# A change to a kernel

A Trainium2 kernel in raw Bass. Each change is traced through the code before it is run; then its result is given, and at the end why.

## The inputs

From the reference program:

~~~python
D_MODEL = 1024
BATCH = 1
SEQ = 512
DEPTH = 2
DEC_BATCH = 8
DEC_SEQ = 4
PAST_LEN = 2048
PAGE_SIZE = 128
HEAD_DIM = 64
NSA_W = D_MODEL // 2
GM_W = D_MODEL // 4
POOL_W = D_MODEL // 4
MIX_W = NSA_W + GM_W + POOL_W
N_HEADS = NSA_W // HEAD_DIM
N_KV_HEADS = 2
GROUP = N_HEADS // N_KV_HEADS
CMP_STRIDE = 16
CMP_LEN = 2 * CMP_STRIDE
CMP_HID = HEAD_DIM
SLC_BLOCK = 64
SLC_TOPK = 16
WINDOW = 512
WIN_QB = 128
SLC_QC = 32
FORCE_SCORE = 1.0e4
ROPE_THETA = 10000.0
SCALE = HEAD_DIM ** -0.5
GM_HEADS = GM_W // HEAD_DIM
GM_CHUNK = 128
POOL_GROUPS = 4
POOL_GW = POOL_W // POOL_GROUPS
POOL_WINDOWS = (2, 4, 8, 16)
POOL_HIST = max(POOL_WINDOWS) - 1
D_FF = 256 * ((8 * D_MODEL // 3 + 255) // 256)
ALPHA = (2 * DEPTH) ** 0.25
BETA = (8 * DEPTH) ** -0.25
LN_EPS = 1e-5
Q_W = N_HEADS * HEAD_DIM
KV_W = 2 * N_KV_HEADS * HEAD_DIM
GATE_W = 3 * N_HEADS
N_IN = SPLITS[-1] + POOL_W
kernel_name = 'nsa_gmlp_pool_hybrid_step'
~~~

The reference program's inputs, by name, type and shape:

~~~text
x_prompt: float32 [1, 512, 1024]
x_sample: float32 [8, 4, 1024]
cache_kv_cmp: float32 [2, 160, 128, 2, 2, 64]
cache_kv_slc: float32 [2, 160, 128, 2, 2, 64]
state_kv_win: float32 [2, 8, 512, 2, 2, 64]
state_pool: float32 [2, 8, 15, 256]
page_table: int32 [8, 16]
ln_g: float32 [2, 3, 1024]
ln_b: float32 [2, 3, 1024]
ffn_w_in: float32 [2, 2, 1024, 5632]
ffn_w_out: float32 [2, 2, 2816, 1024]
w_in: float32 [2, 1024, 2072]
w_o: float32 [2, 1024, 1024]
cmp_pe: float32 [2, 2, 32, 64]
cmp_w1: float32 [2, 2, 32, 64, 64]
cmp_w2: float32 [2, 2, 64, 64]
gm_ln_g: float32 [2, 256]
gm_ln_b: float32 [2, 256]
gm_ws: float32 [2, 4, 128, 128]
gm_b: float32 [2, 4, 128]
pool_w: float32 [2, 4, 64, 64]
pool_scale: float32 [2, 256]
~~~

## The kernel

This version passes the check below. Parts that the changes do not touch are left out, as marked.

~~~python
import numpy as np
import concourse.bass as bass
from concourse import mybir
from contextlib import ExitStack
F32 = mybir.dt.float32
FR = mybir.dt.float32r
BF16 = mybir.dt.bfloat16
I32 = mybir.dt.int32
ACT = mybir.ActivationFunctionType
ALU = mybir.AluOpType
X = mybir.AxisListType.X
ds = bass.ds
P = 128
DEPTH, D, DFF = 2, 1024, 2816
TP, B, TS = 512, 8, 4
NS = B * TS
T = TP + NS
TH = T // 2
KD, KF = D // P, DFF // P
# ... lines 20 to 23 left out
CW, NCH = 352, 6
PJW = CW * NCH
C_KV, C_GT, C_U, C_V, C_P = 512, 1280, 1304, 1560, 1816
NT = TP // P
ROWS = [P] * NT + [NS]
# ... lines 29 to 46 left out
NC_S, NC_P = PAST // 16 - 1, TP // 16 - 1
NTOP = 13
WINS = (2, 4, 8, 16)
NWI, NWO, NCR = 50, 22, 18
NW0 = NWI // 2 - 2
# ... lines 52 to 57 stand in the diff
_at = 0
for _n, _w in (("cos", 5 * 32), ("sin", 5 * 32), ("ident", P), ("ones", P), ("cadd", 4 * 31),
               ("wadd", TS), ("nadd", 2 * NS), ("headm", 24), ("selmap", 32), ("band", 4 * 143), ("band0", 4 * 16),
               ("bandh", 4 * 32), ("bandn", 4 * 32), ("tril", P), ("trils", 32), ("idx", 30), ("eps", 1)):
    CONST[_n] = (_at, _w)
# ... lines 63 to 66 left out
for _n, _w in (("ln", 48), ("gmgb", 512), ("ws", 512), ("gmb", 4), ("wss", 128), ("gmbs", 4), ("pw", 256),
# ... lines 68 to 71 left out
def at(l, per_layer, n):
    return l * per_layer + n
def loads_0(l, s):
    return at(l, NW0, s // 2 + 1 - (s > 2) - (s > KF + 8))
def tile_of(u):
    return NT - 1 - u // 16
def step(l, steps, name):
    return at(l, len(steps), steps.index(name) + 1)
def build(nc, x_in, wi, wo, cmp_t, slc_k, slc_v, win_k, win_v, win_rows, hist_rows, table, par, consts, tri,
# ... lines 81 to 83 left out
    sem = lambda n: ctx.enter_context(nc.semaphore(n))
    with ctx:
        x = sb("x", [P, KD, T])
        N_R, N_Q, N_K, N_C = KD * T, 4 * TP, 2 * TP, 2 * 4096
        at_m = -(-nc.sbuf_base // 32) * 32
        N_KC, N_VC = B * NC_S, B * P
        AT_KC = N_R + N_Q + N_K + N_C + P - NS
        M = sb("M", [P, AT_KC + max(N_KC + N_VC, 4 * T)])
# ... lines 92 to 97 left out
        H = sb("H", [P, KF * T])
# ... lines 99 to 101 left out
        XS = N_R + N_Q + N_K + N_C - 2 * KD * T
        kcT = M[:, AT_KC:AT_KC + N_KC].rearrange("p (b n) -> p b n", b=B)
        vc = M[:, AT_KC + N_KC:AT_KC + N_KC + N_VC].rearrange("p (b n) -> p b n", b=B)
        over = nc.alloc_sbuf_tensor_at
        wi_hi = over("wi_hi", [P, 2, 16, P], FR, offset=at_m)
        wo_hi = [over("wo_hi%d" % p, [P, KF * P], FR, offset=at_m + 4 * (XS - (p + 1) * KF * P)) for p in range(2)]
        KH = (4, 6, KF)
        h_hi = [over("h_hi%d" % n, [P, b - a, T], FR, offset=at_m + 4 * o)
                for n, (a, b, o) in enumerate(((0, KH[0], AT_KC), (KH[0], KH[1], 0), (KH[1], KH[2], XS)))]
        h_lo = over("h_lo", [P, KF, T], FR, offset=at_h)
# ... lines 112 to 117 stand in the diff
        xs_flat = over("xs", [P, 2 * KD * T + P - NS], FR, offset=at_m + 4 * XS)
        xs = xs_flat[:, 0:2 * KD * T].rearrange("p (a k t) -> p a k t", a=2, k=KD)
        Qblk = sb("Qblk", [P, B, 2, TS, 4])
        hidb = sb("hidb", [HD, 4, 2, P])
        Z = sb("Z", [P, 3264])
# ... lines 123 to 128 left out
        PS = ctx.enter_context(nc.psum_tensor("PS", [P, 8, 512], F32))
        cat = R[:, :].rearrange("p (k t) -> p k t", k=KD)
        h = H[:, :].rearrange("p (k t) -> p k t", k=KF)
        pj = H[:, 0:5 * PJW].rearrange("p (t c) -> p t c", t=5)
# ... lines 133 to 136 left out
        sil = Z[:, 0:2 * T].rearrange("p (a h t) -> p a h t", a=2, h=2)
        sq = Z[:, 0:T]
        mu, rs = Z[:, 2 * T:3 * T], Z[:, 3 * T:4 * T]
        ysum, qsum = Z[:, 4 * T:5 * T], Z[:, 5 * T:6 * T]
        WOF = WO[:, :, :].rearrange("p a n -> p (a n)")
        pbuf = WOF[:, 0:3 * TP].rearrange("p (a n) -> p a n", a=3)
# ... lines 143 to 146 left out
        ptbuf = WOF[:, 3 * TP:7 * TP].rearrange("p (a c n) -> p a c n", a=2, c=NT)
# ... lines 148 to 168 left out
        pooled = Z[:, 0:2 * T].rearrange("p (a t) -> p a t", a=2)
# ... lines 170 to 192 left out
        wi_done, wo_done, cr_freed = sem("wi_done"), sem("wo_done"), sem("cr_freed")
        sil_ready, gu_freed = sem("sil_ready"), sem("gu_freed")
        y_ready, y_added, sq_ready = sem("y_ready"), sem("y_added"), sem("sq_ready")
        sums_ready, stats_ready, var_ready, std_ready = (sem("sums_ready"), sem("stats_ready"), sem("var_ready"),
# ... lines 197 to 202 stand in the diff
        pe_ready, peb_ready = sem("pe_ready"), sem("peb_ready")
        cm_ready, cm_freed, hp_ready, hid_ready = sem("cm_ready"), sem("cm_freed"), sem("hp_ready"), sem("hid_ready")
        w2_ready, kc_ready = sem("w2_ready"), sem("kc_ready")
        sm_pe, sm_dve, sm_act, sm_toact = sem("sm_pe"), sem("sm_dve"), sem("sm_act"), sem("sm_toact")
# ... lines 207 to 223 left out
        x_split, first_split = sem("x_split"), sem("first_split")
        half_ready, hi_ready, wo_early = sem("half_ready"), sem("hi_ready"), sem("wo_early")
        waited = sem("waited")
        def own(eng):
            eng.sem_inc(waited, 1)
        block = ctx.enter_context(nc.Block())
        @block.sync
        def _(sp):
            def load_wi(l, s, p):
                sp.wait_ge(wi_done, at(l, NWI, s + 1))
                sp.dma_start(WI[:, p, :, :], wi[ds(l * NWI + s, 1), :, :].rearrange("o p (k n) -> p (o k) n", k=16)
                             ).then_inc(wi_full[p], 16)
            def load_third(l, s):
                sp.dma_start(third_raw, wi[ds(l * NWI + s, 1), :, :].rearrange("o p (k n) -> p (o k) n", k=16)
                             ).then_inc(third_full, 16)
            def load_wo(l, s, p):
                sp.wait_ge(wo_done, at(l, NWO, s + 1))
                sp.dma_start(WO[:, p, :], wo[ds(l * NWO + s, 1), :, :].rearrange("o p n -> p (o n)")
# ... lines 242 to 267 left out
            sp.dma_start(x[:, :, TH:T], x_in[:, :, TH:T]).then_inc(x_late, 16)
# ... lines 269 to 275 left out
            with sp.Fori(0, DEPTH) as l:
# ... lines 277 to 293 left out
                sp.wait_ge(wo_done, at(l, NWO, KD + NCH + 2))
# ... lines 295 to 319 left out
                for n in range(2):
                    sp.dma_start(WO[:, 1, n * HALF:(n + 1) * HALF],
                                 wo[ds(l * NWO + NWO - 1, 1), :, n * HALF:(n + 1) * HALF].rearrange("o p n -> p (o n)")
# ... lines 323 to 328 left out
            for a in range(2):
                sp.wait_ge(x_ready, NX * DEPTH - 2 * KD + KD * (a + 1) + 1)
# ... lines 331 to 336 left out
        def _(pool):
# ... lines 338 to 340 left out
            pool.drain()
            nc.gpsimd.tensor_tensor(xs_flat[:, 2 * KD * T:2 * KD * T + P - NS], pad, pad, ALU.subtract)
            pool.drain().then_inc(set_up, 1)
            def low_wo(n, p):
                pool.wait_ge(wo_rounded, n)
                nc.gpsimd.tensor_tensor(wo_lo[:, p, :], WO[:, p, :], wo_hi[p][:, :].bitcast(F32),
                                        ALU.subtract).then_inc(wo_split, 1)
            def load_groups(l, first, src, a):
                for h in range(2):
                    pool.wait_ge(cr_freed, at(l, NCR, first + 1 + 2 * a + h))
                    own(pool)
                    with pool.Fori(2, 4) as j:
                        pages = nc.values_load_multi_w_load_instructions(
                            pt_sb[0:1, ds(4 * NPG * a + NPG * j + LOT * h, LOT)], engines=[mybir.EngineType.Pool],
                            min_val=0, max_val=NPHYS - 1)[1]
                        for n, page in enumerate(pages):
                            pool.dma_start(CR[:, h, ds((LOT * j + n) * P, P)],
                                           src[ds(l * NPHYS + page, 1), :, :].rearrange("o p n -> p (o n)")
                                           ).then_inc(cr_late[h], 16)
            pool.wait_ge(tab_loaded, 16)
            own(pool)
            with pool.Fori(0, DEPTH) as l:
# ... lines 363 to 372 stand in the diff
                lw = lambda t, n: t[ds(l, 1)].rearrange(n)
                pool.dma_start(lw(o_pool_p, "o s n -> (o s) n"), pj[P - 15:P, NT - 1, C_P:C_P + 256]).then_inc(stored, 16)
                load_groups(l, B, slc_k, 0)
                ops = lw(o_pool_s, "o b s n -> (o b) s n")
                pool.dma_start(ops[:, 0:11, :], lw(hist_rows, "o b s n -> (o b) s n")[:, 4:15, :]).then_inc(stored, 16)
                pool.dma_start(lw(o_pool_s, "o b s n -> (o b) s n")[:, 11:15, :],
                               pj[0:NS, NT, C_P:C_P + 256]).then_inc(stored, 16)
# ... lines 380 to 383 left out
                for i, (op, os) in enumerate(((o_cmp_p, o_cmp_s), (o_slc_p, o_slc_s), (o_win_p, None))):
                    c0 = C_KV + 256 * i
                    pool.dma_start(op[ds(l, 1)].rearrange("o (t p) n -> p (o t) n", p=P),
                                   pj[:, 0:NT, c0:c0 + 256]).then_inc(stored, 16)
                    if os is not None:
                        pool.dma_start(lw(os, "o s n -> (o s) n"), pj[0:NS, NT, c0:c0 + 256]).then_inc(stored, 16)
                    else:
                        pool.dma_start(ows[:, 508:512, :], pj[0:NS, NT, c0:c0 + 256]).then_inc(stored, 16)
                pool.wait_ge(gv_ready, at(l, 1, 1))
                own(pool)
                pool.dma_start(lw(o_gv, "o s n -> (o s) n"), pj[0:NS, NT, C_V:C_V + 256]).then_inc(stored, 16)
# ... lines 395 to 401 left out
                low_wo(at(l, NWR, NCH + 1), 0)
                with pool.Fori(1, KD // 2 - 1) as i:
                    for p in range(2):
                        low_wo(at(l, NWR, NCH + p + 1) + 2 * i, p)
# ... lines 406 to 408 left out
        def _(pe):
            def mm(out, lhsT, rhs, start, stop):
                return nc.tensor.matmul(out, lhsT, rhs, start=start, stop=stop, skip_group_check=True)
            def three(out, ws, xk, first, last):
# ... lines 413 to 415 left out
            def half(l, p, a, ws, x_at=None, between=None):
                for k in range(KD):
                    if x_at is not None:
                        pe.wait_ge(x_split, at(l, NX, x_at + KD * a + k + 1))
# ... lines 420 to 427 left out
            def first_half(l, f, x_at, between=None):
                pe.wait_ge(first_split, at(l, 2, f + 1))
                pe.wait_ge(gu_freed, at(l, 44, 22 * f + 1))
                own(pe)
                half(l, 0, 0, w_first, x_at, between)
            def ffn_in(l, f, x_at):
                def item(n, p, low=None):
                    ws = (wi_hi[:, p, :, :], wi_lo[:, p, :, :] if low is None else low)
                    pe.wait_ge(wi_split, at(l, 2 * (KF - 1), (KF - 1) * f) + n)
                    pe.wait_ge(gu_freed, at(l, 44, 22 * f + 1) + n)
# ... lines 438 to 448 left out
                pe.wait_ge(gu_freed, at(l, 44, 22 * f + 2))
# ... lines 450 to 459 left out
            def ffn_out_3(l, bo):
# ... lines 461 to 468 left out
                def begin(i, p, halves=False, first=False):
                    if first and p == 0:
                        pe.wait_ge(wo_split, at(l, NWR - 3, NCH - 2 + 1))
                    elif first:
                        pe.wait_ge(wo_early, at(l, 3, 3))
                    elif not halves:
                        pe.wait_ge(wo_split, at(l, NWR - 3, NCH - 2 + p) + 2 * i)
                    pe.wait_ge(y_added, at(l, NY, y0 + p + 1) + 2 * i)
# ... lines 477 to 485 left out
                def last_pair():
# ... lines 487 to 497 left out
                    pe.drain().then_inc(wo_done, 2)
# ... lines 499 to 504 left out
            def ffn_out(l, f, bo, beside):
                y0 = Y_AT[0]
                pe.wait_ge(gu_freed, at(l, 44, 22 * (f + 1) + 2))
                own(pe)
                def product(p, k, a):
                    return mm(PS[:, 2 * p + a, 0:TH], WO[:, p, k * P:(k + 1) * P],
                              h[:, k, a * TH:(a + 1) * TH], k == 0, k == KF - 1)
                def begin(i, p):
                    pe.wait_ge(wo_full[p], 16 * (at(l, NWO // 2 - p, bo // 2 + 1) + i))
                    pe.wait_ge(y_added, at(l, NY, y0 + p + 1) + 2 * i)
                    own(pe)
                def item(i, p, first=False):
# ... lines 517 to 519 left out
                    for k in range(KF):
                        for a in range(2):
                            last = product(p, k, a)
# ... lines 523 to 526 left out
                def last_item(i, p):
                    begin(i, p)
                    beside(i, p, 0)
                    for a in range(2):
                        for k in range(KF):
                            last = product(p, k, a)
# ... lines 533 to 537 left out
                    pe.drain().then_inc(wo_done, 1)
# ... lines 539 to 542 left out
                        item(i, p)
                item(KD // 2 - 1, 0)
                last_item(KD // 2 - 1, 1)
            def ln_stats(l, s, a):
                pe.wait_ge(sums_ready, at(l, 6, 2 * s + a + 1))
# ... lines 548 to 554 stand in the diff
                                 k == 0, k == KD - 1)
                def chunk(i, p, first=False):
                    if first:
                        pe.wait_ge(wo_early, at(l, 3, 2))
# ... lines 559 to 573 stand in the diff
                            last = product(0, t, k)
                            if k == KD - 1:
# ... lines 576 to 588 stand in the diff
                    pe.wait_ge(tr_freed, at(l, 10, u + 1))
                    if u >= 8:
                        own(pe)
                    bank = PS[:, 5 + u % 2, :]
                    if u < 8:
                        for t in range(NT):
                            if u < 4:
                                src = pj[:, t, u * P:(u + 1) * P]
                            else:
                                c0 = (C_KV + 256, C_KV + 512, C_KV, C_KV + 128)[u - 4]
                                src = pj[:, t, c0:c0 + P]
                            last = nc.tensor.transpose(bank[:, t * P:(t + 1) * P], src, ident)
                    elif u == 8:
                        for g in range(4):
                            last = nc.tensor.transpose(bank[:, g * NS:(g + 1) * NS], pj[0:NS, NT, g * P:(g + 1) * P],
                                                       ident[0:NS, 0:NS])
                    else:
                        for i in range(2):
                            last = nc.tensor.transpose(bank[:, i * NS:(i + 1) * NS],
                                                       pj[0:NS, NT, C_KV + 256 * (i + 1):C_KV + 256 * (i + 1) + P],
                                                       ident[0:NS, 0:NS])
                    last.then_inc(tr_ready, 1)
            def hidden(v, prompt=False):
                for j in range(8):
                    for kv in range(2 if prompt else 1):
# ... lines 614 to 620 left out
                        last = mm(out, w1[:, 8 * (v % 2) + j, :], src, j == 0 and kv == 0, j == 7)
                last.then_inc(cm_ready, 1)
            def compressed(base, v, n):
                c, hb = v % 2, hidb[:, 2 + v % 2, :, :]
                pe.wait_ge(hid_ready, base + v + 2)
                pe.wait_ge(kc_ready, base + v + 1)
# ... lines 627 to 633 left out
            def compress_pe(l):
                pe.wait_ge(wi_full[0], 16 * loads_0(l, KF))
                pe.wait_ge(par_loaded, 16 * at(l, 1, 1))
                pe.wait_ge(gu_freed, at(l, 44, 22 + 2))
# ... lines 638 to 645 left out
            def compress_beside(l):
                def beside(i, p, after):
# ... lines 648 to 650 left out
                    for v in (2 * p, 2 * p + 1):
                        if after:
                            compressed(base, v, NC_S)
                        else:
                            pe.wait_ge(cm_freed, base + v + 1)
                            hidden(v)
                    if not after:
                        pe.drain().then_inc(cr_freed, 1)
                return beside
            def compress_prompt(l):
                base = at(l, 18, 16)
                pe.wait_ge(tr_freed, at(l, 10, 10 + 2))
                for v in range(2):
                    pe.wait_ge(cm_freed, base + v + 1)
# ... lines 665 to 702 left out
            def win_scores(l):
# ... lines 704 to 715 left out
                pe.drain().then_inc(cr_freed, 1)
# ... lines 717 to 726 left out
            def win_values(l):
# ... lines 728 to 739 left out
                pe.drain().then_inc(cr_freed, 1)
            def slc_scores(l, n):
# ... lines 742 to 754 left out
                pe.drain().then_inc(cr_freed, 1)
# ... lines 756 to 770 left out
            def slc_values(l, n):
# ... lines 772 to 785 left out
                pe.drain().then_inc(cr_freed, 1)
# ... lines 787 to 792 left out
            def give_back(l):
                pe.wait_ge(sm_dve, step(l, DVE_STEPS, "outputs_taken"))
                pe.wait_ge(o_freed, at(l, 16, 16))
                pe.drain().then_inc(wi_done, 2)
            def prompt_compressed(l):
                pe.wait_ge(kc_ready, at(l, 18, 18 + 2))
# ... lines 799 to 823 left out
            def prompt_attention(l, pieces):
                def unit(u):
                    return tile_of(u), u // 4 % 4, u // 2 % 2, u % 2
                def scores(u):
# ... lines 828 to 833 left out
                    mm(PS[:, u % 2, n - P:n], TRI[:, 1, :], TRI[:, 0, :], False, True).then_inc(sc_ready, 1)
# ... lines 835 to 916 left out
            def mixer_out(l):
# ... lines 918 to 920 left out
                def begin(n, q):
                    pe.wait_ge(y_added, at(l, NY, Y_AT[1] + 2 * n + q + 1))
                    own(pe)
                for n in range(KD // 2 - 1):
# ... lines 925 to 933 left out
                    pe.drain().then_inc(wi_done, 1)
# ... lines 935 to 945 left out
                pe.drain().then_inc(wi_done, 1)
# ... lines 947 to 988 left out
        def _(act):
            def af(out, in_, func, **kw):
                return nc.scalar.activation(out, in_, func, **kw)
            def round_wi(l, bi, p, i):
                act.wait_ge(wi_full[p], 16 * ((at(l, NWI // 2, bi // 2 + 1) if p else loads_0(l, bi + 4) - 2) + i))
                af(wi_hi[:, p, :, :], WI[:, p, :, :], ACT.Copy).then_inc(wi_rounded, 1)
            def round_wo(l, bo, p, i):
                act.wait_ge(wo_full[p], 16 * (at(l, NWO // 2 - p, bo // 2 + 1) + i))
                af(wo_hi[p][:, :], WO[:, p, :], ACT.Copy).then_inc(wo_rounded, 1)
            def round_first(l, bi):
                act.wait_ge(wi_full[0], 16 * loads_0(l, bi))
                af(wi_first[:, :, :], WI[:, 0, :, :], ACT.Copy).then_inc(wi_rounded, 1)
            def round_third(l, f):
                act.wait_ge(third_full, 16 * at(l, 2, f + 1))
                af(wi_hi[:, 0, :, :], third_raw, ACT.Copy).then_inc(wi_rounded, 1)
            def ffn_in(l, f, bi):
                def silu(i, p):
                    act.wait_ge(wi_done, at(l, NWI, (KF + 6) * f + p + 3) + 2 * i)
                    act.wait_ge(gu_freed, at(l, 44, 22 * f + p + 1) + 2 * i)
                    af(sil[:, p, :, :], PS[:, 4 * p:4 * p + 2, 0:TH], ACT.Silu).then_inc(sil_ready, 1)
# ... lines 1009 to 1021 left out
            def round_pair(l, k):
                n = (k >= KH[0]) + (k >= KH[1])
                o = k - (0, KH[0], KH[1])[n]
                act.wait_ge(gu_freed, at(l, 44, KF + k + 2 + 2))
                af(h_hi[n][:, o:o + 2, :], h[:, k:k + 2, :], ACT.Copy).then_inc(h_rounded, 1)
# ... lines 1027 to 1031 left out
            def round_wm(l, n):
                act.wait_ge(wi_full[n % 2], 16 * (at(l, NWI // 2, (KF + 2) // 2 + 1 + n // 2) if n % 2
                                                  else loads_0(l, KF + 2 + n)))
                af(wm_hi[:, n % 2, :, :], WI[:, n % 2, :, :], ACT.Copy).then_inc(wm_rounded, 1)
            def mixer_out(l):
                for k in range(KD):
                    act.wait_ge(ct_done, at(l, 3, min(max(k - 2, 1), 3)))
                    af(xs[:, 0, k, :], cat[:, k, :], ACT.Copy).then_inc(cat_rounded, 1)
                round_wm(l, 1)
                for k in range(KD - 2):
                    act.wait_ge(y_added, at(l, NY, Y_AT[1] + k + 3))
                    af(sq, x[:, k, :], ACT.Square).then_inc(sq_ready, 1)
                    if k in (1, 3):
                        round_wm(l, k // 2 + 2)
            def square_half(l, s, n, k, a):
                act.wait_ge(y_added, at(l, NY, Y_AT[s] + n + 3))
                af(sq[:, a * TH:(a + 1) * TH], x[:, k, a * TH:(a + 1) * TH], ACT.Square).then_inc(sq_ready, 1)
            def squares_3(l):
                def square(i, p):
                    act.wait_ge(y_added, at(l, NY, Y_AT[2] + p + 3) + 2 * i)
                    af(sq, x[:, ds(2 * i + p, 1), :].rearrange("p o t -> p (o t)"), ACT.Square).then_inc(sq_ready, 1)
# ... lines 1053 to 1059 left out
                for n in range(2):
                    act.wait_ge(end_full[n], 16 * at(l, 1, 1))
                    s = slice(n * HALF, (n + 1) * HALF)
                    af(wo_hi[1][:, s], WO[:, 1, s], ACT.Copy).then_inc(end_rounded, 1)
            def squares(l, beside):
                def square(i, p):
                    beside(i, p)
                    act.wait_ge(y_added, at(l, NY, Y_AT[0] + p + 3) + 2 * i)
                    af(sq, x[:, ds(2 * i + p, 1), :].rearrange("p o t -> p (o t)"), ACT.Square).then_inc(sq_ready, 1)
# ... lines 1069 to 1073 left out
            def deviation(l, s, a):
                act.wait_ge(var_ready, at(l, 6, 2 * s + a + 1))
                r = rs[:, a * TH:(a + 1) * TH]
                af(r, r, ACT.Sqrt, bias=cst("eps")).then_inc(std_ready, 1)
                act.wait_ge(par_loaded, 16 * at(l, 1, 1))
            def rounded(l, s, a, k):
                act.wait_ge(xn_ready, at(l, NX, 2 * KD * s + KD * a + k + 1))
                sl = slice(a * TH, (a + 1) * TH)
                af(xs[:, 0, k, sl], x[:, k, sl], ACT.Identity, bias=lnp[:, s, 1, k:k + 1]).then_inc(hi_ready, 1)
            def shifted(l, s, a, k):
                act.wait_ge(x_split, at(l, NX, 2 * KD * (s + 1) + KD * a + k + 1))
                xk = x[:, k, a * TH:(a + 1) * TH]
                af(xk, xk, ACT.Identity, bias=lnp[:, s, 1, k:k + 1]).then_inc(x_ready, 1)
            def ln(l, s):
# ... lines 1088 to 1123 left out
                if s == 1:
                    round_third(l, 1)
                for k in range(3, KD):
                    shifted(l, s, 1, k)
                if s == 2:
# ... lines 1129 to 1138 stand in the diff
                        take(i, p)
# ... lines 1140 to 1145 stand in the diff
                for r, ts in ((P, slice(0, NT)), (NS, slice(NT, 5))):
                    last = af(pj[0:r, ts, C_U:C_U + 512], pj[0:r, ts, C_U:C_U + 512], ACT.Gelu_apprx_tanh)
                last.then_inc(acts_done, 1)
            def gelu(base, v, n):
                act.wait_ge(hp_ready, base + v + 1)
                act.wait_ge(w2_ready, base + v + 1)
                af(hidb[:, 2 + v % 2, :, 0:n], hidb[:, 0, :, 0:n], ACT.Gelu_apprx_tanh,
                   bias=peb[:, v % 2:v % 2 + 1]).then_inc(hid_ready, 1)
            def compress_pe(l):
                act.wait_ge(pe_ready, at(l, 1, 1))
                af(peb[:, :], PS[0:HD, 7, 0:2], ACT.Copy)
                act.drain().then_inc(peb_ready, 1)
# ... lines 1158 to 1162 left out
            def cmp_exp(l):
                act.wait_ge(sm_toact, step(l, TO_ACT_STEPS, "cmp_maxima"))
                for a in range(2):
                    last = af(cmp_p[:, a, 0:NC_S], PS[:, 5, a * P:a * P + NC_S], ACT.Exp, bias=neg_max[:, 0, a:a + 1],
                              accum_out=row_sum[:, 0, a:a + 1])
                last.then_inc(sm_act, 1)
            def win_exp(l):
                act.wait_ge(sm_toact, step(l, TO_ACT_STEPS, "win_maxima"))
                for a in range(2):
                    last = af(win_p[:, a, :], win_p[:, a, :], ACT.Exp, bias=neg_max[:, 1, a:a + 1],
                              accum_out=row_sum[:, 1, a:a + 1])
                last.then_inc(sm_act, 1)
            def slc_exp(l, a):
                act.wait_ge(sm_toact, step(l, TO_ACT_STEPS, "slc_maxima_%d" % a))
                af(slc_p[:, a, :], slc_p[:, a, :], ACT.Exp, bias=neg_max[:, 2, a:a + 1],
                   accum_out=row_sum[:, 2, a:a + 1]).then_inc(sm_act, 1)
            def win_columns(l):
                act.wait_ge(sm_pe, step(l, PE_STEPS, "win_turned"))
                for a in range(2):
                    af(win_pT[:, a, :, :], PS[:, 6 + a, :].rearrange("p (c n) -> p c n", c=NW), ACT.Copy)
                af(new_pT[:, 0, :, :], PS[0:NS, 5, 0:256].rearrange("p (a n) -> p a n", a=2), ACT.Copy).then_inc(sm_act, 1)
            def new_columns(l):
                act.wait_ge(sm_pe, step(l, PE_STEPS, "new_turned"))
                af(new_pT[:, 1, :, :], PS[0:NS, 5, 0:256].rearrange("p (a n) -> p a n", a=2), ACT.Copy).then_inc(sm_act, 1)
            def slc_columns(l, n):
                act.wait_ge(sm_pe, step(l, PE_STEPS, "slc_turned_%d" % n))
                af(WI[:, n // 4, n % 4 * 4:n % 4 * 4 + 4, :], PS[:, 6 + n % 2, :].rearrange("p (c n) -> p c n", c=4),
                   ACT.Copy).then_inc(sm_act, 1)
            def key_scores(l, n):
                a, h = n // 2, n % 2
                for q in range(2):
                    act.wait_ge(sk_ready, at(l, 8, 2 * n + q + 1))
                    k0 = (LOT * h + 4 * q) * P
                    af(slc_p[:, a, k0:k0 + 512], PS[:, 6 + q, :], ACT.Copy).then_inc(sk_freed, 1)
            def prompt_compressed(l):
                act.wait_ge(sm_toact, step(l, TO_ACT_STEPS, "cp_scores"))
                af(cp_rows, cp_rows, ACT.Exp).then_inc(sm_act, 1)
                key_scores(l, 0)
            def prompt_attention(l, pieces):
                def turned(u):
# ... lines 1203 to 1207 left out
                    af(ptbuf[:, w % 2, 0:t + 1, u % 2 * P:(u % 2 + 1) * P],
                       PS[:, 2 + u % 2, 0:n].rearrange("p (c n) -> p c n", n=P), ACT.Copy).then_inc(ptc_ready, 1)
# ... lines 1210 to 1221 left out
            def pooling(l):
# ... lines 1223 to 1230 left out
                act.drain()
# ... lines 1232 to 1234 left out
            for a in range(2):
                act.wait_ge((x_loaded, x_late)[a], 16)
                for k in range(KD):
                    sl = slice(a * TH, (a + 1) * TH)
                    af(xs[:, 0, k, sl], x[:, k, sl], ACT.Copy).then_inc(hi_ready, 1)
# ... lines 1240 to 1243 left out
            with act.Fori(0, DEPTH) as l:
# ... lines 1245 to 1251 left out
                af(grs, gmv[:, :, 1], ACT.Sqrt, bias=cst("eps")).then_inc(gstd_ready, 1)
# ... lines 1253 to 1274 left out
        def _(dve):
            V = nc.vector
            def settle():
                dve.drain()
            def tt(out, a, b, op):
                return V.tensor_tensor(out, a, b, op)
# ... lines 1281 to 1291 left out
            def ffn_in(l, f):
                def product(i, p):
                    dve.wait_ge(sil_ready, at(l, 44, 22 * f + p + 1) + 2 * i)
                    V.scalar_tensor_tensor(h[:, ds(2 * i + p, 1), :].rearrange("p o (a t) -> p (o a) t", a=2),
                                           sil[:, p, :, :], 0.5, PS[:, 4 * p + 2:4 * p + 4, 0:TH],
                                           ALU.mult, ALU.mult).then_inc(gu_freed, 1)
# ... lines 1298 to 1315 left out
            def low_h(l):
                for k in range(KH[1], KF, 2):
                    low_pair(l, k)
                dve.wait_ge(wo_rounded, at(l, NWR, NCH + 2))
                tt(wo_lo[:, 1, :], WO[:, 1, :], wo_hi[1][:, :].bitcast(F32), ALU.subtract).then_inc(wo_early, 1)
            def add_y(l, s, beside=None):
# ... lines 1322 to 1324 left out
                dve.wait_ge(x_ready, at(l, NX, 2 * KD * s + 1))
                own(dve)
                def whole(i, p):
# ... lines 1328 to 1331 left out
                    else:
                        dve.wait_ge(wo_done, at(l, NWO, (KD + NCH) * (s // 2) + p + 3) + 2 * i)
# ... lines 1334 to 1337 left out
                    dve.drain().then_inc(y_added, 1)
# ... lines 1339 to 1350 left out
            def add_half(l, s, a, n, after=None):
# ... lines 1352 to 1356 left out
                dve.drain().then_inc(y_added, 1)
# ... lines 1358 to 1362 left out
                if n == len(chunks) - 1:
                    dve.drain().then_inc(sums_ready, 1)
# ... lines 1365 to 1376 left out
            def normalise(l, s, a, beside):
# ... lines 1378 to 1381 left out
                def low(k):
                    dve.wait_ge(hi_ready, at(l, NX, 2 * KD * (s + 1) + KD * a + k + 1))
                    V.scalar_tensor_tensor(xs[:, 1, k, sl], x[:, k, sl], lnp[:, s, 1, k:k + 1],
                                           xs[:, 0, k, sl].bitcast(F32), ALU.add, ALU.subtract).then_inc(x_split, 1)
# ... lines 1386 to 1390 left out
                for k in range(KD + 2):
# ... lines 1392 to 1398 left out
                    if 3 <= k < KD - 1:
                        settle()
                    if k in beside:
                        beside[k]()
            def ln(l, s, after=None):
                dve.wait_ge(par_loaded, 16 * at(l, 1, 1))
                if s == 0:
                    dve.wait_ge(wo_rounded, at(l, NWR, 1))
                    tt(wo_lo[:, 0, :], WO[:, 0, :], wo_hi[0][:, :].bitcast(F32), ALU.subtract).then_inc(wo_early, 1)
# ... lines 1408 to 1413 left out
                    tt(wo_lo[:, 1, :], WO[:, 1, :], wo_hi[1][:, :].bitcast(F32), ALU.subtract).then_inc(wo_early, 1)
# ... lines 1415 to 1424 left out
                if s == 2:
                    for n in range(2):
                        dve.wait_ge(end_rounded, at(l, 2, n + 1))
                        c = slice(n * HALF, (n + 1) * HALF)
                        tt(wo_lo[:, 1, c], WO[:, 1, c], wo_hi[1][:, c].bitcast(F32), ALU.subtract).then_inc(end_split, 1)
                    add_half(l, 2, 0, 0)
                    add_half(l, 2, 0, 1)
                    variance(l, 2, 0)
                    normalise(l, 2, 0, {5: lambda: add_half(l, 2, 1, 0)})
                    low_first(at(l, 2 * KF, 2 * KF + 1))
                    add_half(l, 2, 1, 1)
                    variance(l, 2, 1)
# ... lines 1437 to 1446 stand in the diff
                          for i in range(3)]
                    parts = [(q, 0, 8)] + [(ks[i], 512 + P * i, 2) for i in range(3)]
                    if t:
                        settle()
# ... lines 1451 to 1455 left out
                    settle()
                    for src, o, n in parts:
                        a = ta[:, o:o + n * HD].rearrange("p (n a d) -> p n a d", n=n, a=2)
                        b = tb[:, o:o + n * HD].rearrange("p (n a d) -> p n a d", n=n, a=2)
# ... lines 1460 to 1465 stand in the diff
                wss = prm("wss", NS).rearrange("p (h t) -> p h t", h=4)
                for hh in range(4):
                    tt(ws[:, hh, :], ws[:, hh, :], cst("tril"), ALU.mult)
                    tt(wss[:, hh, :], wss[:, hh, :], cst("trils", NS), ALU.mult)
                dve.wait_ge(acts_done, at(l, 1, 1))
                for t in range(5):
                    V.bn_stats(gst[0:ROWS[t], t, :], pj[0:ROWS[t], t, C_V:C_V + 256])
                settle()
                for t in range(5):
                    V.bn_aggr(gmv[0:ROWS[t], t, :], gst[0:ROWS[t], t, :])
                settle()
# ... lines 1477 to 1479 left out
                settle()
                for t in range(5):
                    r = ROWS[t]
                    v = pj[0:r, t, C_V:C_V + 256]
                    V.tensor_scalar(v, v, gmv[0:r, t, 0:1], grs[0:r, t:t + 1], ALU.subtract, ALU.mult)
                settle()
                for op, o in ((ALU.mult, 0), (ALU.add, 256)):
                    for t in range(5):
                        r = ROWS[t]
                        v = pj[0:r, t, C_V:C_V + 256]
                        tt(v, v, prm("gmgb", r)[:, o:o + 256], op)
                    settle()
                dve.sem_inc(gv_ready, 1)
            def rows_to_cols(l):
                for u in range(10):
# ... lines 1495 to 1514 left out
                    last.then_inc(tr_freed, 1)
            def hidden_sum(base, v, n, pages):
# ... lines 1517 to 1526 left out
                dve.drain().then_inc(cm_freed, 1)
                tt(hidb[:, 0, :, 0:n - 1], hidb[:, 0, :, 0:n - 1], hidb[:, 1, :, 1:n], ALU.add)\
                    .then_inc(hp_ready, 1)
            def compressed(base, v, n, b):
# ... lines 1531 to 1539 left out
                last.then_inc(kc_ready, 1)
# ... lines 1541 to 1561 left out
            def add_rows(br):
# ... lines 1563 to 1565 left out
                dve.drain().then_inc(sm_dve, 1)
            def cmp_maxima(l):
# ... lines 1568 to 1570 left out
                dve.drain().then_inc(sm_toact, 1)
# ... lines 1572 to 1580 left out
            def cmp_take(l):
# ... lines 1582 to 1590 left out
                dve.drain().then_inc(sm_dve, 1)
# ... lines 1592 to 1612 left out
            def mask(l):
# ... lines 1614 to 1616 left out
                dve.drain().then_inc(sm_dve, 1)
            def win_rows(l):
# ... lines 1619 to 1625 left out
                dve.drain().then_inc(sm_dve, 1)
                for a in range(2):
                    maxima_of(l, win_p[:, a, :], 1, a)
                dve.drain().then_inc(sm_toact, 1)
# ... lines 1630 to 1634 left out
            def slc_rows(l, a):
# ... lines 1636 to 1641 left out
                dve.drain().then_inc(sm_toact, 1)
# ... lines 1643 to 1647 left out
            def take_outputs(l):
# ... lines 1649 to 1654 left out
                dve.drain().then_inc(sm_dve, 1)
# ... lines 1656 to 1698 left out
            def prompt_attention(l, pieces):
# ... lines 1700 to 1703 left out
                def weights(u):
# ... lines 1705 to 1710 left out
                    V.tensor_scalar(pbuf[:, u % 3, 0:n], pbuf[:, u % 3, 0:n], w8[:, u % 2:u % 2 + 1],
                                    pj[:, t, gt:gt + 1], ALU.mult, ALU.mult).then_inc(weighted, 1)
                def take(i):
                    t, g = NT - 1 - i // 4, i % 4
                    dve.wait_ge(pv_done, at(l, 32, 2 * i + 2))
                    o = pj[:, t, g * P:(g + 1) * P]
                    tt(o, o, PS[:, 4, 0:P], ALU.add)
                    dve.drain().then_inc(o_freed, 1)
# ... lines 1719 to 1727 left out
            def gather_outputs(l):
                for g in range(4):
                    V.tensor_copy(cat[:, g, 0:TP].rearrange("p (t n) -> p t n", t=NT), pj[:, 0:NT, g * P:(g + 1) * P])
            def gating(l):
                for t in range(5):
                    r = ROWS[t]
                    dve.wait_ge(gm_ready, at(l, 5, t + 1))
                    b = (prm("gmb") if t < NT else prm("gmbs", NS)).rearrange("p (h o) -> p h o", o=1)\
                        .to_broadcast([r, 4, HD])
                    tmp = Z[0:r, 1088:1344].rearrange("p (h d) -> p h d", h=4)
                    tt(tmp, PS[0:r, t, 0:256].rearrange("p (h d) -> p h d", h=4), b, ALU.add)
                    settle()
                    u = pj[0:r, t, C_U:C_U + 256]
                    tt(u, u, Z[0:r, 1088:1344], ALU.mult).then_inc(gm_done, 1)
                    settle()
            def pooling(l):
                for g in range(4):
# ... lines 1745 to 1748 left out
                    V.tensor_copy(pooled[0:HD, g % 2, 0:TP], PS[0:HD, bank, :])
                    V.tensor_copy(pooled[0:HD, g % 2, TP:T], PS[0:HD, bank + 1, 0:NS])
                    dve.drain().then_inc(pd_done, 1)
            def turn_rows(l):
                dve.drain().then_inc(ct_done, 1)
                for k in range(2):
                    dve.wait_ge(ct_ready, at(l, 2, k + 1))
# ... lines 1756 to 1762 stand in the diff
            for a in range(2):
                for k in range(KD):
                    sl = slice(a * TH, (a + 1) * TH)
                    dve.wait_ge(hi_ready, 1 + KD * a + k)
                    tt(xs[:, 1, k, sl], x[:, k, sl], xs[:, 0, k, sl].bitcast(F32), ALU.subtract).then_inc(x_split, 1)
# ... lines 1768 to 1771 left out
            with dve.Fori(0, DEPTH) as l:
# ... lines 1773 to 1794 left out
                for k in range(KD):
                    dve.wait_ge(cat_rounded, at(l, KD, k + 1))
                    tt(xs[:, 1, k, :], cat[:, k, :], xs[:, 0, k, :].bitcast(F32), ALU.subtract).then_inc(cat_split, 1)
# ... lines 1798 to 1938 left out
~~~

## The check

Each version is built for the chip and then run in the instruction-level simulator with its race detector on. The run must end, and the outputs must be finite and agree with the reference within bounds. A version can fail by a data race, a semaphore race, a deadlock, NaN or inf, wrong values, a read of memory that it has not written, or a refusal by the build. The simulator fills memory that was never written with NaN and refuses most reads of bytes that still belong to an earlier tile.

## Change 1, to the kernel above

~~~diff
--- before.py
+++ after.py
@@ -52,6 +52,7 @@
 NWR, HALF = NCH + KD - 1, KF // 2 * P
 NY, Y_AT = 29, (0, 9, 19)
 NHF, HF_AT = 10, (0, 2, 6)
+NPJ = NCH * NT
 NX = 3 * 2 * KD
 CR_DMAS = 4 * NPG + 1 + 2 * NPG + 2 * NPG
 CONST = {}
@@ -112,6 +113,7 @@
         wi_lo = over("wi_lo", [P, 2, 16, P], FR, offset=at_wi)
         wm_hi = over("wm_hi", [P, 2, 16, P], FR, offset=at_wo)
         wi_first = over("wi_first", [P, 16, P], FR, offset=at_m + 4 * (XS - KF * P))
+        x_both = over("x_both", [P, KD * 2 * NS + P - 2 * NS], FR, offset=at_m)
         third_raw = WO[:, 0, 0:2048].rearrange("p (k n) -> p k n", k=16)
         third_lo = over("third_lo", [P, 16, P], FR, offset=at_wo)
         wo_lo = over("wo_lo", [P, 2, KF * P], FR, offset=at_wo)
@@ -197,6 +199,8 @@
                                                          sem("std_ready"))
         xn_ready, x_ready = sem("xn_ready"), sem("x_ready")
         pj_ready, pj_freed, acts_done = sem("pj_ready"), sem("pj_freed"), sem("acts_done")
+        both_ready = sem("both_ready")
+        sp_ready, sp_freed = sem("sp_ready"), sem("sp_freed")
         rope_ready, gvar_ready, gstd_ready, gv_ready = (sem("rope_ready"), sem("gvar_ready"), sem("gstd_ready"),
                                                         sem("gv_ready"))
         tr_ready, tr_freed = sem("tr_ready"), sem("tr_freed")
@@ -363,10 +367,18 @@
                 pool.wait_ge(x_ready, at(l, NX, 1))
                 own(pool)
                 pool.dma_start(PR[:, :], par[ds(l, 1), :, :].rearrange("o p n -> p (o n)")).then_inc(par_loaded, 16)
+                pool.wait_ge(x_split, at(l, NX, 4 * KD))
+                own(pool)
+                both = x_both[:, 0:2 * NS * KD].rearrange("p (k a t) -> p k a t", k=KD, a=2)
+                for a in range(2):
+                    last = nc.gpsimd.tensor_copy(both[:, :, a, :], xs[:, a, :, TP:T].bitcast(F32))
+                last.then_inc(both_ready, 1)
                 with pool.Fori(0, NCH // 2 - 1) as i:
                     for p in range(2):
                         low_wo(at(l, NWR, p + 3) + 2 * i, p)
-                pool.wait_ge(pj_freed, at(l, 30, 30 + 5))
+                pool.wait_ge(pj_freed, at(l, NPJ, NPJ + NT))
+                own(pool)
+                pool.wait_ge(sp_freed, at(l, NCH, NCH + 1))
                 own(pool)
                 pool.wait_ge(wo_done, at(l, NWO, KD + NCH + 2))
                 own(pool)
@@ -548,7 +560,14 @@
                 for i, src in enumerate((ysum, qsum)):
                     mm(PS[:, 4 + 2 * i + a, 0:TH], ones, src[:, a * TH:(a + 1) * TH], True, True).then_inc(stats_ready, 1)
             def project(l):
+                def sample(p, k):
+                    ws = x_both[:, 2 * NS * k:2 * NS * k + P]
+                    for n, part in enumerate((wo_hi[p], wo_lo[:, p, :])):
+                        r = mm(PS[:, NT, 0:CW], ws, part[:, k * CW:(k + 1) * CW], k == 0 and n == 0, k == KD - 1 and n == 1)
+                    return r
                 def product(p, t, k):
+                    if t == NT:
+                        return sample(p, k)
                     return three(PS[:, t, 0:CW],
                                  [xs_flat[:, o:o + P] for o in (k * T + t * P, (KD + k) * T + t * P)],
                                  [w[:, k * CW:(k + 1) * CW] for w in (wo_hi[p], wo_lo[:, p, :])],
@@ -559,15 +578,19 @@
                     else:
                         pe.wait_ge(wo_split, at(l, NWR - 3, p + 1) + 2 * (i - 1))
                     for t in range(5):
-                        pe.wait_ge(pj_freed, at(l, 30, 5 * p + t + 1) + 10 * i)
+                        if t < NT:
+                            pe.wait_ge(pj_freed, at(l, NPJ, NT * p + t + 1) + 2 * NT * i)
+                        else:
+                            pe.wait_ge(sp_freed, at(l, NCH, p + 1) + 2 * i)
                         for k in range(KD):
                             last = product(p, t, k)
-                        last.then_inc(pj_ready, 1)
+                        last.then_inc(pj_ready if t < NT else sp_ready, 1)
                     pe.drain().then_inc(wo_done, 1)
                 pe.wait_ge(wo_early, at(l, 3, 1))
-                pe.wait_ge(pj_freed, at(l, 30, 5))
+                pe.wait_ge(pj_freed, at(l, NPJ, NT))
+                pe.wait_ge(sp_freed, at(l, NCH, 1))
                 own(pe)
-                for a, tiles in ((0, (0, 1)), (1, (2, 3, 4))):
+                for a, tiles in ((0, (0, 1)), (1, (2, 3))):
                     for k in range(KD):
                         pe.wait_ge(x_split, at(l, NX, 2 * KD + KD * a + k + 1))
                         for t in tiles:
@@ -576,13 +599,18 @@
                                 last.then_inc(pj_ready, 1)
                         if a == 0 and k == 1:
                             ln_stats(l, 0, 1)
+                pe.wait_ge(both_ready, at(l, 1, 1))
+                for k in range(KD):
+                    last = product(0, NT, k)
+                last.then_inc(sp_ready, 1)
                 pe.drain().then_inc(wo_done, 1)
                 chunk(0, 1, True)
                 with pe.Fori(1, NCH // 2) as i:
                     for p in range(2):
                         chunk(i, p)
             def rows_to_cols(l):
-                pe.wait_ge(pj_freed, at(l, 30, 30 + 5))
+                pe.wait_ge(pj_freed, at(l, NPJ, NPJ + NT))
+                pe.wait_ge(sp_freed, at(l, NCH, NCH + 1))
                 pe.wait_ge(rope_ready, at(l, 5, 5))
                 own(pe)
                 for u in range(10):
@@ -1129,10 +1157,9 @@
                     round_third(l, 2)
             def project(l):
                 def take(i, p):
-                    for t in range(5):
-                        r = ROWS[t]
-                        act.wait_ge(pj_ready, at(l, 30, 5 * p + t + 1) + 10 * i)
-                        af(pj[0:r, t, ds(2 * CW * i + CW * p, CW)], PS[0:r, t, 0:CW], ACT.Copy)\
+                    for t in range(NT):
+                        act.wait_ge(pj_ready, at(l, NPJ, NT * p + t + 1) + 2 * NT * i)
+                        af(pj[:, t, ds(2 * CW * i + CW * p, CW)], PS[:, t, 0:CW], ACT.Copy)\
                             .then_inc(pj_freed, 1)
                 with act.Fori(0, NCH // 2 - 1) as i:
                     for p in range(2):
@@ -1140,6 +1167,8 @@
                         round_wo(l, KD, p, i + 1)
                 for p in range(2):
                     take(NCH // 2 - 1, p)
+                act.wait_ge(sp_freed, at(l, NCH, NCH + 1))
+                own(act)
                 act.drain()
                 for r, ts in ((P, slice(0, NT)), (NS, slice(NT, 5))):
                     af(pj[0:r, ts, C_GT:C_GT + 24], pj[0:r, ts, C_GT:C_GT + 24], ACT.Sigmoid)
@@ -1437,10 +1466,22 @@
                     low_wi(l, 2, 1, 1)
                     normalise(l, 2, 1, {})
                     low_third(l, 2)
+            def sample_take(l, c):
+                dve.wait_ge(sp_ready, at(l, NCH, c + 1))
+                o = pj[0:NS, NT, c * CW:(c + 1) * CW]
+                V.tensor_copy(o, PS[NS:2 * NS, NT, 0:CW])
+                settle()
+                tt(o, o, PS[0:NS, NT, 0:CW], ALU.add)
+                dve.drain().then_inc(sp_freed, 1)
             def rope(l):
-                dve.wait_ge(pj_freed, at(l, 30, 5 * -(-C_GT // CW) + 5))
+                nq = -(-C_GT // CW)
+                for c in range(nq):
+                    sample_take(l, c)
+                dve.wait_ge(pj_freed, at(l, NPJ, NT * nq + NT))
                 for t in range(5):
                     r = ROWS[t]
+                    if t == NT:
+                        sample_take(l, nq)
                     ta, tb = Z[0:r, 0:896], Z[0:r, 896:1792]
                     q = pj[0:r, t, 0:512].rearrange("p (n a d) -> p n a d", n=8, a=2)
                     ks = [pj[0:r, t, C_KV + 256 * i:C_KV + 256 * i + P].rearrange("p (n a d) -> p n a d", n=2, a=2)
@@ -1460,6 +1501,8 @@
                         tt(src[:, :, 0, :], a[:, :, 0, :], b[:, :, 1, :], ALU.subtract)
                         last = tt(src[:, :, 1, :], a[:, :, 1, :], b[:, :, 0, :], ALU.add)
                     last.then_inc(rope_ready, 1)
+                for c in range(nq + 1, NCH):
+                    sample_take(l, c)
             def gv_norm(l):
                 dve.wait_ge(par_loaded, 16 * at(l, 1, 1))
                 ws = prm("ws").rearrange("p (h t) -> p h t", h=4)
@@ -1756,7 +1799,7 @@
                     V.tensor_copy(cat[:, 4 + k, 0:TP], PS[:, 2 - 2 * k, :])
                     V.tensor_copy(cat[:, 4 + k, TP:T], PS[:, 3 - 2 * k, 0:NS])
                     dve.drain().then_inc(ct_done, 1)
-            for s, n in ((gu_freed, 2), (y_added, 2), (pj_freed, 5), (tr_freed, 2), (cm_freed, 2), (kc_ready, 2)):
+            for s, n in ((gu_freed, 2), (y_added, 2), (pj_freed, NT), (sp_freed, 1), (tr_freed, 2), (cm_freed, 2), (kc_ready, 2)):
                 dve.sem_inc(s, n)
             dve.wait_ge(set_up, 1)
             own(dve)
~~~

### Trace

1. The diff, hunk by hunk.
- `NPJ = NCH * NT` = 24 becomes the per-layer count of `pj_*`.
- `x_both`: FR, 8·64 + 64 = 576 words, at `at_m`.
- New semaphores are `both_ready`, `sp_ready` and `sp_freed`.
- Pool waits `x_split`, copies the 32 sample columns of `xs` high and low into `x_both`, and later also waits `sp_freed`.
- PE `project`: tile 4 (PSUM bank 4) comes from `sample`, with its own semaphores. The first chunk does it after `both_ready`.
- PE `rows_to_cols` waits on both counters.
- ACT `take` covers four tiles. ACT waits `sp_freed` before `act.drain()`.
- DVE `sample_take` is called in `rope` for chunks 0..3, 4 and 5.
- The initial credits become `pj_freed` 4 and `sp_freed` 1.

2. Where does `x_both` lie, in words from `at_m`? N_R = 8·544 = 4352, N_Q = 2048, N_K = 1024, N_C = 8192, so XS = 15616 − 8704 = 6912. `wo_hi[0]` is 4096..6911, `wo_hi[1]` is 1280..4095, and `xs` starts at 6912. `x_both` is 0..575, clear of all three. It overlaps `wi_hi` (0..4095), `h_hi[1]` (offset 0) and probably `cat` through `R`.

3. Can Pool overwrite `wi_hi` or `h_hi[1]` while PE reads it? Pool waits `x_split` ≥ 48l + 32. The prologue gives 16 and norm 0 of layer l gives 16 more, so the wait needs the last low part of norm 0. That follows `y_added`, which follows PE's output matmuls, which stand after the FFN-in matmuls in PE order. The previous layer's `h_hi[1]` reads are older still. ACT's `round_third` writes `wi_hi` in `ln` with s 1 or 2; both come after the layer's projection. The overwrite is ordered.

4. Are the source columns ready? `low(k)` waits `hi_ready` before it writes `xs[:, 1]`, and increments `x_split`. At 48l + 32 both planes of all eight k are written, columns 512..543 included. The next visible write of `xs` is ACT's `mixer_out`, after `ct_done`; PE's project waits `both_ready` long before, so Pool's read is ordered ahead of it.

5. Layout by hand: the view `(k a t)` puts k, a, t at 64k + 32a + t. For k = 0, `ws` is 0..127: columns 0..31 high, 32..63 low, 64..127 the data of k = 1. For k = 7 it is 448..575, where 512..575 are not written by the copies. Is this an unwritten read? Those bytes are inside `wi_hi[:, 0]`, which ACT filled in the first FFN, in order before PE. They feed only output rows 64..127, which nothing takes. Values from the weights are finite, so no NaN arises, and rows do not mix within a matmul.

6. Is the arithmetic complete? Rows 0..31 of bank 4 get high·(wh + wl), rows 32..63 low·(wh + wl). `sample_take` adds the two row groups. That is the three products of `three` plus the tiny low·low. `part[:, k * CW:(k + 1) * CW]` ends at 8·352 = 2816 = KF·P. Start is true only at k = 0, n = 0. As the Trainium skill's PSUM page states, that clears the bank's bits on the quadrants written; bank 4 has no other open group.

7. Are the operands legal? GpSimd copies SBUF to SBUF and never PSUM; the output is FR and the input values are already rounded planes. The matmul output is 352 fp32, within a 512-word bank. `V.tensor_copy(o, PS[NS:2 * NS, NT, 0:CW])` reads from partition 32 and writes from 0, both quadrant starts. The following add takes one PSUM input and one SBUF input. `settle()` separates the write of `o` from its read.

8. One increment follows two Pool copies. Could the first copy be unfinished at `both_ready`? The Trainium skill's GPSIMD page says each core takes the next instruction after its share of the previous one, and completion needs all eight cores. So completion of the second copy covers the first.

9. `pj` counts. Chunk c, tile t waits `pj_freed` ≥ 24l + 4c + t + 1: credit 4 covers chunk 0, and chunk 1 tile 0 needs 5, given by the first take. Chunk 5 tile 3 needs 24, met after 20 takes. ACT waits `pj_ready` ≥ 24l + 4c + t + 1. The first chunk increments in order 0, 1, 2, 3 through tiles (0, 1), (2, 3). The end wait is 24l + 28 = 4 + 24(l + 1). All agree.

10. `sp` counts. Chunk c waits `sp_freed` ≥ 6l + c + 1: 1 for c = 0, 3 for c = 2, 6 for c = 5. Take c waits `sp_ready` ≥ 6l + c + 1. The final waits are 6l + 7. All increments of `sp_freed` are DVE's and of `sp_ready` PE's, one outstanding at a time. No wait can be met by a foreign increment.

11. Is there a cycle? PE chunk 1 now needs DVE to have taken sample chunk 0. DVE takes it at the head of `rope`, after `ln` has produced both early low parts. Chunks 0..3 are taken, then `pj_freed` 24l + 20 (4 + 16) is met by ACT, which needs nothing from DVE there. Tiles 0..3 rotate, then chunk 4, tile 4, chunk 5. PE's chunks 4 and 5 need only splits by Pool and the credits. ACT's wait for 6l + 7 comes after all its takes and `round_wo` calls, and `rope` waits for no activation. Pool's `x_split` wait stands after the `par` load that `ln` needs, and norm 0 uses `wo_early` from DVE, not Pool's splits. The DVE loop body is left out, so calls between `ln` and `rope` are not visible. No cycle appears in the lines printed.

12. Is bank 4 shared wrongly? `ln_stats` for a = 0 writes banks 4 and 6, and for a = 1 banks 5 and 7. Sample chunk 0 is later than every `x_split` of norm 0, hence after DVE's reading of the statistics. Each take ends in `dve.drain().then_inc(sp_freed, 1)` before PE rewrites the bank. ACT no longer touches bank 4 in this phase.

13. `pj` tile 4 now has DVE as writer. H was `h`, read by PE; DVE writes after `sp_ready`, later in PE order. Rotation needs columns up to 1152; chunks 0..3 reach 1407. `rope` of tile 4 follows the drains. ACT's Sigmoid and Gelu wait for all six chunks, PE's transposes and Pool's stores too. Rotated columns below 1280 are disjoint from ACT's.

14. Who writes words 0..575 while chunks 1..5 still read `x_both`? The visible candidates are `cat`, written after the projection, and `wi_hi` and `h_hi`, in the second FFN. Aliases in lines 92 to 97 are left out. The printed lines show no writer.

15. Weighing: counters balance, every new read has an ordered writer, and the borrowed 64 columns hold finite old weights. The riskiest access is Pool's write of `x_both` over `wi_hi`, closed by `pool.wait_ge(x_split, at(l, NX, 4 * KD))`. The version should pass, with remaining doubt in the hidden users of that region.

Verdict before the run: it passes the check (chance of passing: 82 in 100).

### Result

The version read memory that it had not written, or went out of bounds.

~~~text
RuntimeError: Attempt to read data for sbuf tensor x_both_59 (id: 21) accessed memory that's potentially conflicting with
  - wi_hi_49 (line 107, 
~~~

## Trying a fix

The message refuses a read through `x_both` (id 21) of bytes that `wi_hi`, made at line 107, holds; it is cut after that entry, so further owners and the instruction are not shown. In `sample`, `ws` covers 64k to 64k + 127. At k = 7 that is words 448..575. Pool's two copies fill only 0..511, since `both` ends at 2·32·8 = 512. Words 512..575 still belong to `wi_hi`, which spans 0..4095 from the same `at_m` and was written in the first FFN. Finite old weights feeding unused rows do not make this an allowed read, and `sample` with its 128-wide slice set it off. A repair that keeps `x_both` where it lies and its 128-wide slices has to write the last 64 words in every layer, because `wi_hi` comes back over them, before `both_ready`. Pool can copy the zero pad of `xs_flat`, which it made at set-up.

~~~diff
--- before.py
+++ after.py
@@ -371,4 +371,6 @@
                 own(pool)
                 both = x_both[:, 0:2 * NS * KD].rearrange("p (k a t) -> p k a t", k=KD, a=2)
+                nc.gpsimd.tensor_copy(x_both[:, 2 * NS * KD:2 * NS * KD + P - 2 * NS],
+                                      xs_flat[:, 2 * KD * T:2 * KD * T + P - 2 * NS].bitcast(F32))
                 for a in range(2):
                     last = nc.gpsimd.tensor_copy(both[:, :, a, :], xs[:, a, :, TP:T].bitcast(F32))
~~~

All 576 words of `x_both` are now written by Pool before `both_ready`, so the k = 7 slice reads no word of `wi_hi`. The source words 15616..15679 lie in the 96-word pad between `xs` and `AT_KC`, which the old tile 4 already read. No count or allocation changes. The remaining risks are a left-out alias that writes words 0..575 during the later chunks, and an ordering fault that the early stop hid. Chance of passing: 83 in 100.

The patched version passed the check.

The run confirms that writing words 512..575 lets the version pass; it was not run on a chip. The program's taken results are as before: the added copy feeds only output rows 64..127 of bank 4, which `sample_take` never reads, so it quiets the check with a real write. It gives up no part of the change and adds one Pool copy per layer. That the source pad is zero rests on left-out lines, and the pass does not need it.

## Why change 1 failed

The deciding rule is the check's stated one: most reads of bytes that still belong to an earlier tile are refused, whatever their values, and this matmul's read is among them. Before the change tile 4 took its slices from `xs_flat`, whose pad Pool had written at set-up under that name.

On a chip the unused rows would hold unused products, since a matmul computes `lhsT.T @ rhs` and no stationary column enters another's row. Checker only, on that reading; not run on a chip.

The trace in hindsight. Step 5 found the exact place and closed it wrongly: "512..575 are not written by the copies", then "Those bytes are inside `wi_hi[:, 0]`, which ACT filled". It took finite old contents as enough. The declaration `over("x_both", [P, KD * 2 * NS + P - 2 * NS], ...)` beside the view `x_both[:, 0:2 * NS * KD]` shows the 64-word gap. The code also fills the tail of `xs_flat`, `[2 * KD * T:2 * KD * T + P - NS]`, on Pool at set-up, a printed hint that a pad needs its own write. Step 15 repeated the error with "the borrowed 64 columns hold finite old weights", and its "every new read has an ordered writer" fails for these words, which had no writer as `x_both` until the patched version.

Step 8 holds, and its argument covers the patch's added copy as well, since the increment still stands on the last copy. The layout numbers of step 5 recount correctly.

To carry over. When an operand reads more of an aliased buffer than its useful columns, compare every word it reads, the last slice's end above all, with the words written under that same name; dead output rows do not excuse the read in this check.
